# A change to a kernel

A Trainium2 kernel in Tile. Each change is traced through the code before it is run; then its result is given, and at the end why.

## The inputs

From the reference program:

~~~python
D_MODEL = 2048
BATCH = 1
SEQ = 256
DEPTH = 1
DEC_BATCH = 1
DEC_SEQ = 64
PAST_LEN = 256
CHUNK = 64
Q_BLOCK = 128
SB_HEAD_DIM = 128
SB_HEADS = D_MODEL // 256
SB_WIDTH = SB_HEADS * SB_HEAD_DIM
SGU_GROUP_DIM = 128
SGU_GROUPS = D_MODEL // 256
SGU_WIDTH = SGU_GROUPS * SGU_GROUP_DIM
SGU_LEN = 128
D_FF = -(-8 * D_MODEL // (3 * 256)) * 256
IN_COLS = 3 * SB_WIDTH + 2 * SGU_WIDTH + 2 * D_MODEL
EPS = 1e-6
kernel_name = "stickbreak_sgu_hybrid_stream_step"
_drawn_inputs = setup_inputs
def setup_inputs(seed: int = 0) -> dict:
    key = jax.random.key(seed)
    ks = jax.random.split(key, 20)
    f32 = jnp.float32
    n = lambda k, shape, s: (jax.random.normal(k, shape, f32) * s)
    return {
        "x_prompt": n(ks[0], (BATCH, SEQ, D_MODEL), 1.0),
        "x_sample": n(ks[1], (DEC_BATCH, DEC_SEQ, D_MODEL), 1.0),
        "cache_k": n(ks[2], (DEPTH, DEC_BATCH, PAST_LEN, SB_HEADS, SB_HEAD_DIM), 1.0),
        "cache_v": n(ks[3], (DEPTH, DEC_BATCH, PAST_LEN, SB_HEADS, SB_HEAD_DIM), 1.0),
        "norm_mix": 1.0 + n(ks[4], (DEPTH, D_MODEL), 0.02),
        "w_in": n(ks[5], (DEPTH, D_MODEL, IN_COLS), D_MODEL ** -0.5),
        "b_gate": n(ks[6], (DEPTH, 2 * D_MODEL), 0.02),
        "sgu_norm": 1.0 + n(ks[7], (DEPTH, SGU_WIDTH), 0.02),
        "w_spatial": n(ks[8], (DEPTH, SGU_GROUPS, SGU_LEN, SGU_LEN), SGU_LEN ** -0.5),
        "b_spatial": 1.0 + n(ks[9], (DEPTH, SGU_GROUPS, SGU_LEN), 0.1),
        "w_branch_a": n(ks[10], (DEPTH, SB_WIDTH, D_MODEL), SB_WIDTH ** -0.5),
        "w_branch_b": n(ks[11], (DEPTH, SGU_WIDTH, D_MODEL), SGU_WIDTH ** -0.5),
        "w_out": n(ks[12], (DEPTH, D_MODEL, D_MODEL), D_MODEL ** -0.5),
        "norm_ffn": 1.0 + n(ks[13], (DEPTH, D_MODEL), 0.02),
        "w_gate_up": n(ks[14], (DEPTH, D_MODEL, 2 * D_FF), D_MODEL ** -0.5),
        "w_down": n(ks[15], (DEPTH, D_FF, D_MODEL), D_FF ** -0.5),
        "norm_final": 1.0 + n(ks[16], (D_MODEL,), 0.02),
    }
def setup_inputs(seed=0):
    import zlib
    import numpy as np
    out = dict(_drawn_inputs(seed))
    spreads = {}
    factors = {'norm_mix': 2.743, 'b_gate': 8.0, 'sgu_norm': 2.84, 'norm_ffn': 4.174, 'norm_final': 2.903}
    for name, (base, spread) in spreads.items():
        noise = np.random.default_rng([zlib.crc32(name.encode()), seed]).standard_normal(out[name].shape)
        drawn = base * np.exp(spread * noise) if base else spread * noise
        out[name] = __import__('jax').numpy.asarray(drawn.astype(out[name].dtype))
    for name, factor in factors.items():
        out[name] = (out[name] * factor).astype(out[name].dtype)
    return out
~~~

## The kernel

This version passes the check below.

~~~python
from contextlib import ExitStack
import concourse.bass as bass
import concourse.tile as tile
from concourse import mybir
from concourse.masks import make_identity
from concourse._compat import with_exitstack
F32 = mybir.dt.float32
F32R = mybir.dt.float32r
AF = mybir.ActivationFunctionType
ALU = mybir.AluOpType
P = 128
TP = 256
TS = 64
T = TP + TS
D = 2048
KD = D // P
H = 8
HALF = 8
FF = 5632
KF = FF // P
SLICES = ((0, 16), (16, 16), (32, 12))
PAST = 256
EPS = 1e-6
NEG = -1.0e30
QSCALE = 128.0 ** -0.5
WARM = 10
START_BUFS = 8
@with_exitstack
def stream_step(ctx: ExitStack, tc: tile.TileContext, xT, w_in, w_a, w_b, w_out, w_gu, w_down,
                gains, ws_t, bs, ck_t, cv, y_t, k_t, v_t, sv_t):
    nc = tc.nc
    pool = lambda name, bufs=1, **kw: ctx.enter_context(tc.tile_pool(name=name, bufs=bufs, **kw))
    const = pool("const")
    wraw = pool("wraw", 3)
    wsplit = pool("wsplit", 4)
    big = pool("big")
    tmp = pool("tmp", 2)
    psum = pool("psum", space=bass.MemoryType.PSUM)
    def acc():
        return psum.tile([P, 512], F32, tag="acc", bufs=3, name="acc")
    def aux():
        return psum.tile([P, 512], F32, tag="aux", bufs=4, name="aux")
    def aux1():
        return psum.tile([P, 512], F32, tag="aux1", bufs=1, name="aux1")
    state = {"tick": 0}
    later: dict[int, list] = {}
    def at(tick, fn, *a):
        assert tick > state["tick"], (tick, state["tick"])
        later.setdefault(tick, []).append((fn, a))
    def tick():
        state["tick"] += 1
        for fn, a in later.pop(state["tick"], ()):
            fn(*a)
    def weights(src, n, view=lambda t: t):
        raw = wraw.tile([P, HALF * P], F32, tag="raw", name="raw")
        d = nc.sync.dma_start(out=view(raw[:, : n * P]), in_=src)
        if state["tick"] < 4:
            tc.keep_in_program_order(d)
        wh = wsplit.tile([P, HALF * P], F32R, tag="wh", name="wh")
        wl = wsplit.tile([P, HALF * P], F32R, tag="wl", name="wl")
        nc.scalar.copy(out=wh[:, : n * P], in_=raw[:, : n * P])
        nc.vector.tensor_tensor(out=wl[:, : n * P], in0=raw[:, : n * P],
                                in1=wh[:, : n * P].bitcast(F32), op=ALU.subtract)
        return wh, wl
    def product(ps, w, j, x, first, last):
        wh, wl = w
        a, b = wh[:, j * P : (j + 1) * P], wl[:, j * P : (j + 1) * P]
        nc.tensor.matmul(ps[:, :T], a, x[0], start=first, stop=False, skip_group_check=True)
        nc.tensor.matmul(ps[:, :T], a, x[1], start=False, stop=False, skip_group_check=True)
        nc.tensor.matmul(ps[:, :T], b, x[0], start=False, stop=last, skip_group_check=True)
    def block(src, act, on=None):
        ps = acc()
        nk = len(act)
        if on is not None:
            nc.scalar.copy(out=ps[:, :T], in_=on)
        for k0 in range(0, nk, HALF):
            n = min(HALF, nk - k0)
            w = weights(src[:, k0 * P : (k0 + n) * P], n)
            for j in range(n):
                product(ps, w, j, act[k0 + j], on is None and k0 + j == 0, k0 + j == nk - 1)
            tick()
        return ps[:, :T]
    def slot(tag):
        return big.tile([P, T], F32R, tag=tag, bufs=32, name=tag)
    def pair(name):
        return big.tile([P, 2 * T], F32, tag="D", bufs=8, name=name)
    def halves(n, name):
        out, both = [], []
        for i in range(n):
            if i % 2 == 0:
                t = pair(name)
                both.append(t)
            out.append(t[:, i % 2 * T : (i % 2 + 1) * T])
        return out, both
    def split(tag, src):
        hi, lo = slot(tag), slot(tag)
        nc.scalar.copy(out=hi, in_=src)
        nc.vector.tensor_tensor(out=lo, in0=src, in1=hi.bitcast(F32), op=ALU.subtract)
        return hi, lo
    def gained(tag, src, gain):
        hi, lo = slot(tag), slot(tag)
        nc.scalar.activation(out=hi, in_=src, func=AF.Copy, scale=gain)
        nc.vector.scalar_tensor_tensor(out=lo, in0=src, scalar=gain, in1=hi.bitcast(F32),
                                       op0=ALU.mult, op1=ALU.subtract)
        return hi, lo
    def t320(tag, bufs=2, dt=F32):
        return tmp.tile([P, T], dt, tag=tag, bufs=bufs, name=tag)
    const.tile([P, 48], F32, name="margin")
    mones = const.tile([P, P], F32, name="mones")
    tc.keep_in_program_order(nc.gpsimd.memset(mones, -1.0))
    gain = const.tile([P, 88], F32, name="gain")
    nc.scalar.dma_start(out=gain, in_=gains)
    g_mix, g_ffn, g_fin = gain[:, 0:16], gain[:, 16:32], gain[:, 32:48]
    g_sgu, b_gate = gain[:, 48:56], gain[:, 56:88]
    eps_t = const.tile([P, 1], F32, name="eps_t")
    nc.gpsimd.memset(eps_t, EPS)
    mhalf = const.tile([P, T // 32], F32, name="mhalf")
    nc.gpsimd.memset(mhalf, -0.5)
    warm = const.tile([P, 1], F32, name="warm")
    nc.scalar.activation(out=warm, in_=eps_t, func=AF.Square)
    tiny = const.tile([P, 1], F32, name="tiny")
    nc.gpsimd.memset(tiny, 1e-20)
    ident = const.tile([P, P], F32, name="ident")
    make_identity(nc, ident)
    class Norm:
        def __init__(self, name, total, width):
            self.name, self.width = name, width
            self.total, self.part, self.turned = total, t320("ev"), t320("bb")
        def fold(self, n):
            src = self.total if n == 64 else self.part
            dst = self.part if n == 64 else self.turned
            nc.scalar.copy(out=dst[0:n], in_=src[n : 2 * n])
            return lambda: nc.vector.tensor_tensor(out=dst[0:n], in0=src[0:n], in1=dst[0:n], op=ALU.add)
        def root(self):
            c = t320("ev")
            nc.vector.transpose(out=c[0:32], in_=self.turned[0:32])
            ms, col = (const.tile([P, T // 32], F32, tag=t, name=t) for t in ("ms", "root"))
            nc.vector.tensor_reduce(out=ms[0:32], in_=c[0:32].rearrange("t (b p) -> t b p", p=32),
                                    axis=mybir.AxisListType.X, op=ALU.add)
            nc.vector.tensor_scalar(out=ms[0:32], in0=ms[0:32], scalar1=1.0 / self.width, scalar2=EPS,
                                    op0=ALU.mult, op1=ALU.add)
            nc.gpsimd.tensor_tensor(out=col[0:32], in0=ms[0:32], in1=mhalf[0:32], op=ALU.pow)
            self.col = col
        def spread(self):
            for q in range(32, P, 32):
                tc.keep_in_program_order(nc.scalar.copy(out=self.col[q : q + 32], in_=self.col[0:32]))
            r = const.tile([P, T], F32, tag="rms", bufs=2, name=self.name)
            tc.keep_in_program_order(nc.vector.transpose(
                out=r, in_=self.col.unsqueeze(2).broadcast_to([P, T // 32, 32])))
            return r
    def norm(name, total, width):
        r = Norm(name, total, width)
        r.fold(64)()
        r.fold(32)()
        r.root()
        return r
    class Squares:
        def __init__(self, name):
            self.total = const.tile([P, T], F32, tag="total", bufs=2, name=name)
            self.n = 0
        def add(self, src, engine=None):
            if self.n == 0:
                nc.scalar.activation(out=self.total, in_=src, func=AF.Square)
            else:
                sq = t320("sq", 1)
                nc.scalar.activation(out=sq, in_=src, func=AF.Square)
                (engine or nc.gpsimd).tensor_tensor(out=self.total, in0=self.total, in1=sq, op=ALU.add)
            self.n += 1
    w_qkv = w_in[0 : 3 * H].rearrange("(b h) p k -> b p h k", h=H)
    xs = []
    first = [[acc(), acc()], [aux(), aux()], [aux(), aux()]]
    totx = const.tile([P, T], F32, tag="total", bufs=2, name="totx")
    xp = [pair("x") for _ in range(KD // 2)]
    dummy = aux1()
    unit = nc.const_aps.tensor(1.0, [P, P], F32)
    for _ in range(WARM):
        nc.tensor.matmul(dummy[:, :P], unit, unit, start=True, stop=True)
    def load_x(c, n):
        nc.sync.dma_start(out=xp[c // 2].rearrange("p (c t) -> p c t", c=2)[:, c % 2 : c % 2 + n, :],
                          in_=xT[:, c : c + n, :])
    def load_w(b, c, n):
        raw = spool.tile([P, HALF * P], F32, tag="raw0", bufs=START_BUFS, name="raw0")
        nc.sync.dma_start(out=raw[:, : 2 * n * P].rearrange("p (h k) -> p h k", h=2),
                          in_=w_qkv[b, :, 0:2, c * P : (c + n) * P])
        return raw
    def split_w(raw, n, chunks=None):
        w = ws[-1] if chunks and chunks.start else tuple(
            wsplit.tile([P, HALF * P], F32R, tag=t, name=t) for t in ("wh", "wl"))
        r, h, l = (t[:, : 2 * n * P].rearrange("p (h k) -> p h k", h=2) for t in (raw, *w))
        if chunks:
            r, h, l = (t[:, :, chunks.start * P : chunks.stop * P] for t in (r, h, l))
        nc.scalar.copy(out=h, in_=r)
        nc.vector.tensor_tensor(out=l, in0=r, in1=h.bitcast(F32), op=ALU.subtract)
        return w
    def use_w(b, wh, wl, c, n):
        for w, parts, last in ((wh, (0, 1), False), (wl, (0,), True)):
            for j in range(n):
                for h in range(2):
                    for i in parts:
                        nc.tensor.matmul(first[b][h][:, :T], w[:, (h * n + j) * P : (h * n + j + 1) * P],
                                         xs[c + j][i], start=not last and c + j + i == 0,
                                         stop=last and c + j == KD - 1)
    def x_split(c, n):
        for m in range(c, c + n):
            xs.append(gained("A", xp[m // 2][:, m % 2 * T : (m % 2 + 1) * T], g_mix[:, m : m + 1]))
    def squares(c, n):
        for x in xp[c // 2 : (c + n) // 2]:
            if x is xp[0]:
                nc.scalar.activation(out=sqx, in_=x, func=AF.Square)
            else:
                s = spool.tile([P, 2 * T], F32, tag="xx", bufs=1, name="xx")
                nc.scalar.activation(out=s, in_=x, func=AF.Square)
                nc.vector.tensor_tensor(out=sqx, in0=sqx, in1=s, op=ALU.add)
    ENGINES = {mybir.EngineType.SP, mybir.EngineType.Activation, mybir.EngineType.DVE, mybir.EngineType.PE}
    got = {}
    STEPS = ((0, 2), (2, 2), (4, 4), (8, 4), (12, 4))
    with tc.tile_pool(name="start", bufs=1) as spool, tc.manual_schedule(engines=ENGINES):
        sqx = spool.tile([P, 2 * T], F32, name="sqx")
        load_x(0, 2)
        raws = {(0, 0): load_w(0, 0, 2)}
        for b, c in ((1, 0), (2, 0)):
            raws[b, c] = load_w(b, c, 2)
        for i, (c, n) in enumerate(STEPS[1:], 1):
            for m in range(c, c + n, 2):
                load_x(m, 2)
            if c == 8:
                load_x(12, 2)
                load_x(14, 2)
            for b in range(3):
                raws[b, c] = load_w(b, c, n)
            if c == 8:
                break
        for b in range(3):
            raws[b, 12] = load_w(b, 12, 4)
        for c, n in STEPS:
            ws = []
            if c == 0:
                x_split(0, 1)
                ws.append(split_w(raws[0, 0], n, slice(0, 1)))
                x_split(1, 1)
                split_w(raws[0, 0], n, slice(1, 2))
            else:
                x_split(c, n)
                ws.append(split_w(raws[0, c], n))
            if c == 12:
                squares(12, 4)
                nc.vector.tensor_tensor(out=totx, in0=sqx[:, :T], in1=sqx[:, T:], op=ALU.add)
                rx = Norm("rx", totx, D)
            for b, k in ((1, 64), (2, 32)):
                add = rx.fold(k) if c == 12 else lambda: None
                ws.append(split_w(raws[b, c], n))
                add()
            for b in range(3):
                use_w(b, *ws[b], c, n)
            if c in (2, 4, 8):
                squares(0 if c == 2 else c, 4)
            if c == 12:
                rx.root()
    attn = {}
    att_ctx = ExitStack()
    apool = att_ctx.enter_context(tc.tile_pool(name="attn", bufs=1))
    wst = apool.tile([P, H, P], F32, name="wst")
    bsb = apool.tile([P, H, P], F32, name="bsb")
    wso = apool.tile([P, H // 2, P], F32, name="wso")
    nc.gpsimd.memset(wso, 0.0)
    def gate_load():
        tc.keep_in_program_order(nc.sync.dma_start(out=wst.rearrange("p g t -> p (g t)"), in_=ws_t))
        nc.gpsimd.memset(wst[64:128, :, 0:64], 0.0)
        by_pair = ws_t.rearrange("p (g j t) -> j p g t", j=2, t=P)
        for j in range(2):
            r = slice(j * TS, (j + 1) * TS)
            nc.gpsimd.dma_start(out=wso[r, :, r], in_=by_pair[j, 0:TS, :, 0:TS])
    def bias_load():
        tc.keep_in_program_order(
            nc.gpsimd.dma_start(out=bsb.rearrange("p g t -> p (g t)"), in_=bs.to_broadcast([P, H * P])))
    Z, KT = 384, T + PAST
    mdiag = apool.tile([P, P], F32, name="mdiag")
    nc.gpsimd.memset(mdiag, 0.0)
    nc.gpsimd.affine_select(out=mdiag, in_=mdiag, pattern=[[-1, P]], base=0, channel_multiplier=1,
                            compare_op=ALU.is_gt, fill=NEG)
    mown = apool.tile([P, TS], F32, name="mown")
    wown = apool.tile([P, P], F32, name="wown")
    nc.gpsimd.memset(wown, 0.0)
    ROWS = (slice(0, TS), slice(TS, P))
    for r in ROWS:
        nc.gpsimd.tensor_copy(mown[r, :], mdiag[r, r])
    def att_new(p):
        attn[p] = {"q": apool.tile([P, 2, T], F32, tag="q", bufs=2, name="q"),
                   "k": apool.tile([P, 2, KT], F32, tag="k", bufs=2, name="k"),
                   "v": apool.tile([P, 2, T], F32, tag="v", bufs=2, name="v")}
    U16 = mybir.dt.uint16
    def planes(name, n):
        return pair(name)[:, 0:n].bitcast(U16).rearrange("p (w n) -> p w n", w=2)
    def apart(to, src):
        nc.scalar.copy(out=to, in_=src.bitcast(U16).rearrange("p (n w) -> p w n", w=2))
    def turn(src):
        to = planes("turned", src.shape[2])
        flat = lambda t: t.rearrange("p w n -> p (w n)")
        tc.keep_in_program_order(nc.sync.dma_start(
            out=flat(to).rearrange("p (b r) -> p b r", r=P), in_=flat(src), transpose=True))
        return to
    def together(to, src):
        nc.vector.tensor_copy(to.bitcast(U16).rearrange("p (n w) -> p w n", w=2), src)
    def att_keys(p):
        d = (nc.sync if p else nc.gpsimd).dma_start(
            out=attn[p]["k"][:, :, T:KT],
            in_=ck_t[:, 2 * p * PAST : (2 * p + 2) * PAST].rearrange("p (h t) -> p h t", h=2))
        if p:
            tc.keep_in_program_order(d)
    def att_rows(p):
        cvt = attn[p]["cv"] = apool.tile([P, 2, 2, P], F32, tag="cv", name="cv")
        tc.keep_in_program_order(nc.sync.dma_start(out=cvt.rearrange("p i h d -> p i (h d)"),
                                                   in_=cv[:, :, 2 * p * P : (2 * p + 2) * P]))
    def parts(src, engine=None):
        n = src.free_size()
        hi, lo = (slot("B")[:, 0:n] for _ in range(2))
        view = lambda t: t.rearrange("p (j d) -> p j d", j=src.shape[1]) if len(src.shape) == 3 else t
        nc.scalar.copy(out=view(hi), in_=src)
        (engine or nc.vector).tensor_tensor(out=view(lo), in0=src, in1=view(hi.bitcast(F32)), op=ALU.subtract)
        return hi, lo
    THREE = ((0, 0), (0, 1), (1, 0))
    def att_parts(p):
        s = attn[p]
        s["qp"] = parts(s["q"][:, :, P:TP])
        s["kp"] = [parts(s["k"][:, j, 0:TP]) for j in range(2)]
        own = s["qs"] = slot("B")[:, 0 : 4 * TS].rearrange("p (j w t) -> p j w t", j=2, w=2)
        new = s["q"][:, :, TP:T]
        nc.scalar.copy(out=own[:, :, 0], in_=new)
        nc.vector.tensor_tensor(out=own[:, :, 1], in0=new, in1=own[:, :, 0].bitcast(F32), op=ALU.subtract)
    def att_past(p):
        s = attn[p]
        s["ks"] = [parts(s["k"][:, j, TP:KT], nc.gpsimd if p or j == 0 else nc.vector) for j in range(2)]
    def att_scores(p):
        s = attn[p]
        q, k, qp = s["q"], s["k"], s["qp"]
        za, zs = (aux(), aux()), (aux(), aux())
        for j in range(2):
            nc.tensor.matmul(za[j][:, 0:P], q[:, j, 0:P], k[:, j, 0:P], start=True, stop=True)
            for a, b in THREE:
                nc.tensor.matmul(za[j][:, P:Z], qp[a][:, j * P : (j + 1) * P], s["kp"][j][b], start=a + b == 0, stop=a == 1)
        for j in range(2):
            for b in range(2):
                nc.tensor.matmul(zs[j][:, 0 : KT - TP], s["qs"][:, j].rearrange("p w t -> p (w t)"), s["ks"][j][b],
                                 start=b == 0, stop=b == 1)
        z = s["z"] = pair("z0"), pair("z1")[:, 0 : Z + TS]
        for j in range(2):
            diag = [t[:, 0:Z].rearrange("p (i t) -> p i t", i=3)[:, 0:3:2, :] for t in (z[j], za[j])]
            nc.vector.tensor_tensor(out=diag[0], in0=diag[1], in1=mdiag.unsqueeze(1).broadcast_to([P, 2, P]), op=ALU.add)
            nc.vector.tensor_copy(z[j][:, P : 2 * P], za[j][:, P : 2 * P])
        low = t320("mg", 1)
        for j, r in enumerate(ROWS):
            nc.scalar.copy(out=low[r, :], in_=zs[j][ROWS[1 - j], 0:T])
        for j, r in enumerate(ROWS):
            nc.vector.tensor_tensor(out=z[0][r, Z:], in0=zs[j][r, TS : TS + PAST], in1=low[r, TS:], op=ALU.add)
            nc.vector.tensor_tensor(out=z[1][r, Z:], in0=zs[j][r, 0:TS], in1=low[r, 0:TS], op=ALU.add)
        nc.vector.tensor_tensor(out=z[1][:, Z:], in0=z[1][:, Z:], in1=mown, op=ALU.add)
        if p == 0:
            tc.keep_in_program_order(nc.scalar.preload_act_table_set("natural_log_exp_and_others"))
        es = []
        for zz in z:
            e = pair("e")[:, : zz.shape[1]]
            nc.scalar.activation(out=e, in_=zz, func=AF.Abs)
            nc.scalar.activation(out=e, in_=e, func=AF.Exp, scale=-1.0)
            nc.scalar.activation(out=e, in_=e, func=AF.Ln, bias=1.0)
            nc.vector.scalar_tensor_tensor(out=e, in0=zz, scalar=0.0, in1=e, op0=ALU.max, op1=ALU.add)
            es.append(e)
        for j, lo, hi, begin in ((0, 0, P, 0.0), (0, P, Z, 0.0), (1, 0, P, 0.0), (1, P, Z, 0.0),
                                 (1, Z, Z + TS, 0.0), (0, Z, Z + PAST, es[1][:, Z : Z + 1])):
            back = es[j][:, lo:hi][:, ::-1]
            nc.vector.tensor_tensor_scan(out=back, data0=unit[:, 0:1].broadcast_to([P, hi - lo]), data1=back,
                                         initial=begin, op0=ALU.mult, op1=ALU.add)
        for zz, e in zip(z, es):
            nc.vector.tensor_tensor(out=zz, in0=zz, in1=e, op=ALU.subtract)
        nc.scalar.activation(out=z[0], in_=z[0], func=AF.Exp)
        nc.scalar.activation(out=z[1][:, 0:Z], in_=z[1][:, 0:Z], func=AF.Exp)
        for r in ROWS:
            nc.scalar.activation(out=wown[r, r], in_=z[1][r, Z:], func=AF.Exp)
        y = s["wp"] = planes("wp0", 5 * P), planes("wp1", 4 * P)
        apart(y[0], z[0])
        apart(y[1][:, :, 0:Z], z[1][:, 0:Z])
        apart(y[1][:, :, Z:], wown)
    def att_turn(p, what):
        s = attn[p]
        s[what] = [turn(t) for t in ((s["vp"],) if what == "vt" else s["wp"])]
    def att_join(p, what):
        s = attn[p]
        t = s[what]
        if what == "vt":
            av = s["av"] = apool.tile([P, 5 * P], F32, tag="av", name="av")
            together(av, t[0])
            s["ap"] = parts(av[:, 0 : 4 * P].rearrange("p (j d) -> p j d", j=2)[:, :, 0:P])
        else:
            wt = s["wt"] = apool.tile([P, 9 * P], F32, tag="wt", name="wt")
            together(wt[:, 0 : 5 * P], t[0])
            together(wt[:, 5 * P :], t[1])
            s["tp"] = [parts(wt[:, j * 5 * P : j * 5 * P + TP]) for j in range(2)]
    def att_out(p):
        s = attn.pop(p)
        wt, av, cvt = s["wt"], s["av"], s["cv"]
        po = aux1(), aux()
        mm = lambda out, a, b, first, last: nc.tensor.matmul(out, a, b, start=first, stop=last, skip_group_check=True)
        mm(po[0][:, TP : TP + P], av[:, 4 * P :], wt[:, 8 * P :], True, False)
        for j, r in enumerate(ROWS):
            for i in range(2):
                lo = Z + i * P + j * TS
                mm(po[0][:, TP + j * TS : TP + (j + 1) * TS], cvt[:, i, j, :], wt[:, lo : lo + TS], False, i == 1)
        for j in range(2):
            w = wt[:, j * 5 * P : j * 5 * P + Z]
            for a, b in THREE:
                mm(po[j][:, 0:TP], s["ap"][a][:, j * P : (j + 1) * P], s["tp"][j][b], a + b == 0, False)
            mm(po[j][:, P:TP], av[:, (2 * j + 1) * P : (2 * j + 2) * P], w[:, TP:], False, True)
        aT[2 * p] = split("B", po[0][:, 0:T])
        hi, lo = aT[2 * p + 1] = slot("B"), slot("B")
        for r, src in ((slice(0, TP), po[1][:, 0:TP]), (slice(TP, T), po[0][:, T : T + TS])):
            nc.scalar.copy(out=hi[:, r], in_=src)
            nc.vector.tensor_tensor(out=lo[:, r], in0=src, in1=hi[:, r].bitcast(F32), op=ALU.subtract)
    aT: dict[int, tuple] = {}
    def head_out(name, ps, h):
        s = attn[h // 2]
        o = s[name][:, h % 2, 0:T]
        if name == "q":
            nc.vector.scalar_tensor_tensor(out=o, in0=ps, scalar=QSCALE, in1=got["rx"],
                                           op0=ALU.mult, op1=ALU.mult)
        else:
            nc.vector.tensor_tensor(out=o, in0=ps, in1=got["rx"], op=ALU.mult)
            nc.gpsimd.dma_start(out=(k_t if name == "k" else v_t)[h], in_=o)
        if name == "v":
            j = h % 2
            if j == 0:
                s["vp"] = planes("vp", 5 * P)
            apart(s["vp"][:, :, j * TP : (j + 1) * TP], o[:, 0:TP])
            apart(s["vp"][:, :, 4 * P + j * TS : 4 * P + (j + 1) * TS], o[:, TP:T])
    def first_out():
        got["rx"] = rx.spread()
        for name, b in (("q", 0), ("k", 1), ("v", 2)):
            for h in range(2):
                head_out(name, first[b][h][:, :T], h)
    def attend(p, now):
        at(now + 2, att_scores, p)
        at(now + 5, att_turn, p, "vt")
        at(now + 11, att_rows, p)
        at(now + 8, att_join, p, "vt")
        at(now + 12, att_turn, p, "wt")
        at(now + 14, att_join, p, "wt")
        at(now + 16, att_out, p)
    att_new(0)
    at(state["tick"] + 1, first_out)
    at(state["tick"] + 2, att_parts, 0)
    at(state["tick"] + 2, att_keys, 0)
    at(state["tick"] + 3, att_past, 0)
    attend(0, state["tick"] + 2)
    at(state["tick"] + 14, gate_load)
    at(state["tick"] + 16, bias_load)
    for h in range(2, H):
        if h % 2 == 0:
            att_new(h // 2)
            at(state["tick"] + 6, att_keys, h // 2)
            at(state["tick"] + 9, att_past, h // 2)
        for name, b in (("k", 1), ("q", 0), ("v", 2)):
            head_out(name, block(w_in[b * H + h], xs), h)
        if h % 2:
            att_parts(h // 2)
            attend(h // 2, state["tick"])
    sq = Squares("sq_v")
    vs, _ = halves(H, "vs")
    for g in range(H):
        ps = block(w_in[4 * H + g], xs)
        t = t320("ev")
        nc.vector.tensor_tensor(out=t, in0=ps, in1=got["rx"], op=ALU.mult)
        nc.scalar.activation(out=vs[g], in_=t, func=AF.Gelu_apprx_tanh)
        sq.add(vs[g])
    nv = norm("rv", sq.total, H * P)
    us, _ = halves(H, "us")
    bT: dict[int, tuple] = {}
    vplane, vturned, vnat = {}, {}, {}
    def sgu_norm():
        got["rv"] = nv.spread()
    def sgu_gain(p):
        own = apool.tile([P, 2, T], F32, tag="q", bufs=2, name="vown")[:, 0, 0:P]
        for j in range(2):
            g = 2 * p + j
            for out, r in ((vs[g][:, 0:TP], slice(0, TP)), (own[:, j * TS : (j + 1) * TS], slice(TP, T))):
                nc.vector.scalar_tensor_tensor(out=out, in0=vs[g][:, r], scalar=g_sgu[:, g : g + 1],
                                               in1=got["rv"][:, r], op0=ALU.mult, op1=ALU.mult)
            nc.gpsimd.dma_start(out=sv_t[g], in_=own[:, j * TS : (j + 1) * TS])
        y = vplane[p] = planes("vsp", 5 * P)
        for j in range(2):
            apart(y[:, :, j * TP : (j + 1) * TP], vs[2 * p + j][:, 0:TP])
        apart(y[:, :, 4 * P :], own)
    def sgu_turn(p):
        vturned[p] = turn(vplane.pop(p))
    def sgu_join(p):
        t = apool.tile([P, 5 * P], F32, tag="av", name="vsn") if p % 2 else apool.tile([P, 9 * P], F32, tag="wt", name="vsn")
        together(t[:, 0 : 5 * P], vturned.pop(p))
        vnat[p] = t[:, 0 : 5 * P].rearrange("p (i d) -> p i d", i=5)
    def sgu_mix(p):
        vn = vnat.pop(p)
        pg = [aux(), aux()]
        nc.tensor.matmul(pg[0][:, 256:384], vn[:, 4], wso[:, p], start=True, stop=True)
        for i in range(4):
            nc.tensor.matmul(pg[i // 2][:, i % 2 * P : (i % 2 + 1) * P], vn[:, i], wst[:, 2 * p + i // 2, :],
                             start=True, stop=True)
        for j in range(2):
            g = 2 * p + j
            b = t320("bb")
            nc.vector.tensor_tensor(out=b[:, 0:TP].rearrange("p (i t) -> p i t", i=2),
                                    in0=pg[j][:, 0:TP].rearrange("p (i t) -> p i t", i=2),
                                    in1=bsb[:, g : g + 1, :].broadcast_to([P, 2, P]), op=ALU.add)
            nc.vector.tensor_tensor(out=b[:, TP:T], in0=pg[0][:, TP + j * TS : TP + (j + 1) * TS],
                                    in1=bsb[:, g, 0:TS], op=ALU.add)
            nc.vector.tensor_tensor(out=b, in0=b, in1=us[g], op=ALU.mult)
            bT[g] = split("B", b)
    base = state["tick"]
    at(base + 1, sgu_norm)
    for p, mix in enumerate((9, 11, 14, 18)):
        at(base + 1 + 3 * p, sgu_gain, p)
        at(base + 6 + 3 * p, sgu_turn, p)
        at(base + (8, 10, 13, 16)[p], sgu_join, p)
        at(base + mix, sgu_mix, p)
    for g in range(H):
        ps = block(w_in[3 * H + g], xs)
        t = t320("ev")
        nc.vector.tensor_tensor(out=t, in0=ps, in1=got["rx"], op=ALU.mult)
        nc.scalar.activation(out=us[g], in_=t, func=AF.Gelu_apprx_tanh)
    mctx = ExitStack()
    merged = []
    for m in range(KD):
        gate = []
        for i in range(2):
            ps = block(w_in[5 * H + i * KD + m], xs)
            t = t320("ev")
            nc.vector.tensor_tensor(out=t, in0=ps, in1=got["rx"], op=ALU.mult)
            gt = t320(f"gate{i}", 1)
            nc.scalar.activation(out=gt, in_=t, func=AF.Sigmoid, bias=b_gate[:, i * KD + m : i * KD + m + 1])
            gate.append(gt)
        if m == 0:
            att_ctx.close()
            mpool = mctx.enter_context(tc.tile_pool(name="merged", bufs=1))
        ps = block(w_a[m], [aT[h] for h in range(H)])
        t = t320("mg", 1)
        nc.vector.tensor_tensor(out=t, in0=ps, in1=gate[0], op=ALU.mult)
        ps = block(w_b[m], [bT[g] for g in range(H)])
        nc.vector.tensor_tensor(out=gate[1], in0=ps, in1=gate[1], op=ALU.mult)
        nc.vector.tensor_tensor(out=t, in0=t, in1=gate[1], op=ALU.add)
        hi = mpool.tile([P, T], F32R, tag="C", bufs=32, name="mh")
        lo = mpool.tile([P, T], F32R, tag="C", bufs=32, name="ml")
        nc.scalar.copy(out=hi, in_=t)
        nc.vector.tensor_tensor(out=lo, in0=t, in1=hi.bitcast(F32), op=ALU.subtract)
        merged.append((hi, lo))
    (hs, ypair), hg = halves(KD, "h"), []
    sq = Squares("sq_h")
    for m in range(KD):
        x = t320("xr")
        tc.keep_in_program_order(nc.sync.dma_start(out=x, in_=xT[:, m, :]))
        ps = block(w_out[m], merged)
        nc.vector.tensor_tensor(out=hs[m], in0=ps, in1=x, op=ALU.add)
        hg.append(gained("A", hs[m], g_ffn[:, m : m + 1]))
        sq.add(hs[m], nc.vector if m == KD - 1 else None)
    mctx.close()
    nh = norm("rh", sq.total, D)
    at(state["tick"] + 2, lambda: got.update(rh=nh.spread()))
    sqf = Squares("sq_f")
    last = const.tile([P, T], F32, name="last")
    PIECES = (slice(0, P), slice(P, T))
    keep = tc.keep_in_program_order
    for s0, n in SLICES:
        act = []
        pend = []
        def finish(pg, pu):
            t = t320("ev")
            nc.vector.tensor_tensor(out=t, in0=pg, in1=got["rh"], op=ALU.mult)
            nc.scalar.activation(out=t, in_=t, func=AF.Silu)
            u = t320("bb")
            nc.vector.tensor_tensor(out=u, in0=pu, in1=got["rh"], op=ALU.mult)
            nc.vector.tensor_tensor(out=u, in0=u, in1=t, op=ALU.mult)
            act.append(split("B", u))
        for j in range(s0, s0 + n):
            pg = block(w_gu[j], hg)
            pu = block(w_gu[KF + j], hg)
            finish(pg, pu)
        if s0 + n == KF:
            keep(nc.scalar.preload_act_table_set("abs_reciprocal_sqrt_and_small"))
        for m in range(KD):
            end = s0 + n == KF and m == KD - 1
            ps = block(w_down[m][:, s0 * P : (s0 + n) * P], act, hs[m] if end else None)
            if end:
                for r in PIECES:
                    keep(nc.scalar.activation(out=last[:, r], in_=ps[:, r], func=AF.Square))
                keep(nc.vector.tensor_scalar(out=hs[m], in0=ps, scalar1=g_fin[:, m : m + 1], scalar2=None,
                                             op0=ALU.mult))
            else:
                nc.vector.tensor_tensor(out=hs[m], in0=ps, in1=hs[m], op=ALU.add)
            if s0 + n < KF:
                continue
            if m < KD - 1:
                sqf.add(hs[m], nc.vector)
                if m == 0:
                    nc.vector.tensor_scalar(out=sqf.total, in0=sqf.total, scalar1=EPS * D / P, scalar2=None, op0=ALU.add)
                keep(nc.vector.tensor_scalar(out=hs[m], in0=hs[m], scalar1=g_fin[:, m : m + 1], scalar2=None,
                                             op0=ALU.mult))
    inner, outer = PIECES
    COLS = (slice(P, TP), slice(TP, T))
    ps, cols = aux1(), aux()
    keep(nc.tensor.matmul(cols[:, 1:2], mones, tiny, start=True, stop=False, skip_group_check=True))
    for i, t in enumerate((sqf.total, last)):
        keep(nc.tensor.matmul(ps[:, inner], mones, t[:, inner], start=i == 0, stop=i == 1))
        for c, r in enumerate(COLS):
            keep(nc.tensor.matmul(cols[0 : r.stop - r.start, c : c + 1], t[:, r], mones[:, 0:1], start=False,
                                  stop=i == 1, skip_group_check=True))
    near, root, half = const.tile([P, T], F32, tag="rms", bufs=2, name="near"), t320("ev"), t320("bb")
    ms, col = (const.tile([P, 2], F32, name=t) for t in ("mean", "power"))
    x, e = root[:, inner], half[:, inner]
    keep(nc.scalar.activation(out=x, in_=ps[:, inner], func=AF.Abs_reciprocal_sqrt, scale=-1.0 / D))
    keep(nc.scalar.activation(out=e, in_=x, func=AF.Square, scale=(0.5 / D) ** 0.5))
    keep(nc.vector.tensor_scalar(out=ms[:, 0:2], in0=cols[:, 0:2], scalar1=-1.0 / D, scalar2=None, op0=ALU.mult))
    keep(nc.gpsimd.tensor_tensor(out=col[:, 0:2], in0=ms[:, 0:2], in1=mhalf[:, 0:2], op=ALU.pow))
    keep(nc.vector.tensor_tensor(out=e, in0=e, in1=ps[:, inner], op=ALU.mult))
    keep(nc.vector.scalar_tensor_tensor(out=near[:, inner], in0=e, scalar=1.5, in1=x, op0=ALU.add, op1=ALU.mult))
    far = aux()
    awake = acc()
    for _ in range(4):
        keep(nc.tensor.matmul(awake[:, :P], unit, unit, start=True, stop=True))
    for c, r in enumerate(COLS):
        keep(nc.tensor.matmul(far[:, r], col[:, c : c + 1].to_broadcast([P, P]), ident[:, 0 : r.stop - r.start],
                              start=c == 0, stop=c == 1, skip_group_check=True))
    queues = [nc.sync, nc.scalar]
    def times(c, n, t, engine):
        y = ypair[c // 2].rearrange("p (c t) -> p c t", c=2)[:, c % 2 : c % 2 + n, t]
        f = (near if t is inner else far)[:, t].unsqueeze(1).broadcast_to([P, n, t.stop - t.start])
        keep(engine.tensor_tensor(out=y, in0=y, in1=f, op=ALU.mult))
    def store(c, n, t):
        y = ypair[c // 2].rearrange("p (c t) -> p c t", c=2)[:, c % 2 : c % 2 + n, t]
        keep(queues[0].dma_start(out=y_t[:, c : c + n, t], in_=y))
        queues.reverse()
    EARLY, POOLED = 4, 10
    for c, n in ((0, 1), (1, 1), (2, 2)):
        times(c, n, inner, nc.vector)
        store(c, n, inner)
    keep(nc.gpsimd.tensor_copy(col[:, 0:1], hs[EARLY - 1][:, 0:1]))
    for c in range(EARLY, POOLED, 2):
        times(c, 2, inner, nc.gpsimd)
    for c, n in ((0, 1), (1, 1), (2, 2)):
        times(c, n, outer, nc.vector)
        store(c, n, outer)
    for c in range(EARLY, KD, 2):
        if c >= POOLED:
            times(c, 2, inner, nc.vector)
        times(c, 2, outer, nc.vector)
        store(c, 2, slice(0, T))
def _blocks(w):
    k, c = w.shape
    return w.reshape(k // P, P, c // P, P).transpose(2, 1, 0, 3).reshape(c // P, P, k)
def _columns(v):
    return v.reshape(-1, P).T
def kernel(**inputs):
    import numpy as np
    import concourse.bacc as bacc
    from concourse.bass_utils import run_bass_kernel_spmd
    a = {k: np.asarray(v) for k, v in inputs.items()}
    x = np.concatenate([a["x_prompt"][0], a["x_sample"][0]], axis=0)
    arrays = {
        "xT": x.T.reshape(KD, P, T).transpose(1, 0, 2),
        "w_in": _blocks(a["w_in"][0]),
        "w_a": _blocks(a["w_branch_a"][0]),
        "w_b": _blocks(a["w_branch_b"][0]),
        "w_out": _blocks(a["w_out"][0]),
        "w_gu": _blocks(a["w_gate_up"][0]),
        "w_down": _blocks(a["w_down"][0]),
        "gains": np.concatenate([_columns(a[n].reshape(-1)) for n in
                                 ("norm_mix", "norm_ffn", "norm_final", "sgu_norm", "b_gate")], axis=1),
        "ws_t": a["w_spatial"][0].transpose(2, 0, 1).reshape(P, H * P),
        "bs": a["b_spatial"][0].reshape(1, H * P),
        "ck_t": a["cache_k"][0, 0].transpose(2, 1, 0).reshape(P, H * PAST),
        "cv": a["cache_v"][0, 0].reshape(2, P, H * P).transpose(1, 0, 2),
    }
    arrays = {n: np.ascontiguousarray(v) for n, v in arrays.items()}
    outs = {"y_t": (P, KD, T), "k_t": (H, P, T), "v_t": (H, P, T), "sv_t": (H, P, TS)}
    nc = bacc.Bacc("TRN2", target_bir_lowering=False, num_devices=1)
    args = [nc.dram_tensor(n, v.shape, F32, kind="ExternalInput").ap() for n, v in arrays.items()]
    args += [nc.dram_tensor(n, s, F32, kind="ExternalOutput").ap() for n, s in outs.items()]
    with tile.TileContext(nc) as tc:
        stream_step(tc, *args)
    r = run_bass_kernel_spmd(nc, [arrays], core_ids=[0]).results[0]
    def rows(t):
        return np.ascontiguousarray(t.transpose(2, 0, 1))
    y, k, v, sv = rows(r["y_t"].transpose(1, 0, 2)), rows(r["k_t"]), rows(r["v_t"]), rows(r["sv_t"])
    return (
        y[:TP].reshape(1, TP, D), y[TP:].reshape(1, TS, D),
        k[:TP].reshape(1, 1, TP, H, P), v[:TP].reshape(1, 1, TP, H, P),
        k[TP:].reshape(1, 1, TS, H, P), v[TP:].reshape(1, 1, TS, H, P),
        sv.reshape(1, 1, TS, H * P),
    )
~~~

## The check

Each version is built for the chip and then run in the instruction-level simulator with its race detector on. The run must end, and the outputs must be finite and agree with the reference within bounds. A version can fail by a data race, a semaphore race, a deadlock, NaN or inf, wrong values, a read of memory that it has not written, or a refusal by the build. The simulator fills memory that was never written with NaN and refuses most reads of bytes that still belong to an earlier tile. Tile gives a tile its slot at its first write; tiles of one tag take their slots in the order in which the code first writes them, while other ready work may be reordered; a deadlock over slots is found when the kernel is built.

## Change 1, to the kernel above

~~~diff
--- before.py
+++ after.py
@@ -118,8 +118,8 @@
     nc.gpsimd.memset(mhalf, -0.5)
     warm = const.tile([P, 1], F32, name="warm")
     nc.scalar.activation(out=warm, in_=eps_t, func=AF.Square)
-    tiny = const.tile([P, 1], F32, name="tiny")
-    nc.gpsimd.memset(tiny, 1e-20)
+    share = const.tile([P, 1], F32, name="share")
+    nc.gpsimd.memset(share, 1.0 / D)
     ident = const.tile([P, P], F32, name="ident")
     make_identity(nc, ident)
     class Norm:
@@ -579,6 +579,8 @@
             pu = block(w_gu[KF + j], hg)
             finish(pg, pu)
         if s0 + n == KF:
+            ps_end, cols = aux1(), aux()
+            keep(nc.vector.memset(cols[:, 0:2], 0.0))
             keep(nc.scalar.preload_act_table_set("abs_reciprocal_sqrt_and_small"))
         for m in range(KD):
             end = s0 + n == KF and m == KD - 1
@@ -600,21 +602,18 @@
                                              op0=ALU.mult))
     inner, outer = PIECES
     COLS = (slice(P, TP), slice(TP, T))
-    ps, cols = aux1(), aux()
-    keep(nc.tensor.matmul(cols[:, 1:2], mones, tiny, start=True, stop=False, skip_group_check=True))
     for i, t in enumerate((sqf.total, last)):
-        keep(nc.tensor.matmul(ps[:, inner], mones, t[:, inner], start=i == 0, stop=i == 1))
+        keep(nc.tensor.matmul(ps_end[:, inner], mones, t[:, inner], start=i == 0, stop=i == 1))
         for c, r in enumerate(COLS):
-            keep(nc.tensor.matmul(cols[0 : r.stop - r.start, c : c + 1], t[:, r], mones[:, 0:1], start=False,
+            keep(nc.tensor.matmul(cols[0 : r.stop - r.start, c : c + 1], t[:, r], share, start=False,
                                   stop=i == 1, skip_group_check=True))
     near, root, half = const.tile([P, T], F32, tag="rms", bufs=2, name="near"), t320("ev"), t320("bb")
-    ms, col = (const.tile([P, 2], F32, name=t) for t in ("mean", "power"))
+    col = const.tile([P, 2], F32, name="power")
     x, e = root[:, inner], half[:, inner]
-    keep(nc.scalar.activation(out=x, in_=ps[:, inner], func=AF.Abs_reciprocal_sqrt, scale=-1.0 / D))
+    keep(nc.scalar.activation(out=x, in_=ps_end[:, inner], func=AF.Abs_reciprocal_sqrt, scale=-1.0 / D))
     keep(nc.scalar.activation(out=e, in_=x, func=AF.Square, scale=(0.5 / D) ** 0.5))
-    keep(nc.vector.tensor_scalar(out=ms[:, 0:2], in0=cols[:, 0:2], scalar1=-1.0 / D, scalar2=None, op0=ALU.mult))
-    keep(nc.gpsimd.tensor_tensor(out=col[:, 0:2], in0=ms[:, 0:2], in1=mhalf[:, 0:2], op=ALU.pow))
-    keep(nc.vector.tensor_tensor(out=e, in0=e, in1=ps[:, inner], op=ALU.mult))
+    keep(nc.gpsimd.tensor_tensor(out=col[:, 0:2], in0=cols[:, 0:2], in1=mhalf[:, 0:2], op=ALU.pow))
+    keep(nc.vector.tensor_tensor(out=e, in0=e, in1=ps_end[:, inner], op=ALU.mult))
     keep(nc.vector.scalar_tensor_tensor(out=near[:, inner], in0=e, scalar=1.5, in1=x, op0=ALU.add, op1=ALU.mult))
     far = aux()
     awake = acc()
~~~

### Trace

1. The hunks in order.
   - Hunk 1: the const tile `tiny` [P,1], filled with 1e-20, becomes `share` [P,1], filled with 1.0 / D.
   - Hunk 2: in the last slice, before the `w_down` loop, `ps_end, cols = aux1(), aux()` is created and `cols[:, 0:2]` is set to 0.0 by VectorE.
   - Hunk 3a: the old `ps, cols = aux1(), aux()` and the `start=True` matmul of `mones` by `tiny` into `cols[:, 1:2]` go away.
   - Hunk 3b: the row sum goes to `ps_end`, and the column sums use `share` as moving operand in place of `mones[:, 0:1]`.
   - Hunk 3c: the tile `ms` and its VectorE `tensor_scalar` go away. The GpSimd `pow` now takes `in0=cols[:, 0:2]`, and the other reads of `ps` are renamed to `ps_end`.

2. Names and first writes. `share` is written by `nc.gpsimd.memset(share, 1.0 / D)` at the top and read only at the end. A search for `tiny` finds its one former reader, which is removed. `ms` inside `Norm.root` is a local of that method, so removing the outer `ms` does not touch it. `ps_end` and `cols` are bound when `s0 + n == KF`, that is for slice (32, 12), since 32 + 12 = 44 = KF. The earlier slices give 16 and 32 and skip the branch. The loop variable `ps` is rebound by `block` in the `w_down` loop, which is why a separate name is used; every later use at the tail reads `ps_end`. The names close.

3. Slots. Does holding `cols` through sixteen `w_down` blocks starve anything? The tag `aux` has 4 slots. Between the memset and the tail, only `block` runs, and it takes `acc()` with 3 slots. The earlier aux tiles belong to the opening k and v products in `first`, to attention and to `sgu_mix`, whose readers come before in program order. At the tail `far = aux()` needs a second slot. Two of four are held, so there is no cycle. `ps_end` is the `aux1` tile, first written by the first tail matmul after the last `att_out` reader. This closes. In banks, 3 + 4 + 1 = 8 of 2 KiB each, unchanged.

4. Does the zero seed work with `start=False` on all matmuls into `cols`? Trips: i=0 with t=`sqf.total`, c=0, r=(128,256) writes `cols[0:128, 0:1]`; c=1, r=(256,320) writes `cols[0:64, 1:2]`. The trips of i=1 with t=`last` write the same places. The Trainium skill's page on PSUM says that VectorE writes leave the written-bits alone, and that a memset to 0.0 with no `first_mm` matmul gives the same answer whether the bit is set or clear. With a set bit, 0 + first product; with a clear bit, overwrite by the first product, which sets the bit. The second trip then adds. No `start=True` goes into this bank in between, because the bank is held by `cols`. The sums in the written cells are right.

5. Scale and sign. Formerly `mones` gave minus the sum and `ms` multiplied by -1/D, a positive mean. Now `share` is 1/2048 = 2^-11, exact, and the product is the positive mean directly. `sqf.total` carries the added EPS*D/P per partition, which sums over 128 partitions to EPS*D, so the mean holds EPS as before. `ps_end` still uses `mones`, with `scale=-1.0 / D`, as before. The matmul operands are both F32 in SBUF: `t[:, r]` with 128 or 64 columns and `share` with one. This closes for value and dtype.

6. The cells `cols[64:128, 1]`. Formerly the removed matmul wrote all 128 rows of column 1 with -128 * 1e-20, and later matmuls added only to rows 0 to 63. Rows 64 to 127 of column 1 were then 1.28e-18 / 2048 = 6.25e-22 after scaling, and the power -0.5 gave about 4e10, finite. Now these rows hold exactly 0.0 from the memset, and no matmul adds to them. With `mhalf` = -0.5, `pow` of 0.0 is infinity in `col[64:128, 1]`.

7. Does that infinity reach an output? For c=1 the matmul is `far[:, 256:320]` = `col[:, 1:2].to_broadcast([P, P])` transposed times `ident[:, 0:64]`. The contraction runs over all 128 partitions. For each output column, rows 64 to 127 contribute inf * 0, which is NaN. So `far[:, 256:320]` would be NaN, and `times(c, n, outer, ...)` would put it in `y_t`. This is a fault on any schedule, if the kernel runs at all.

8. Operand legality of the changed instruction: `keep(nc.gpsimd.tensor_tensor(out=col[:, 0:2], in0=cols[:, 0:2], in1=mhalf[:, 0:2], op=ALU.pow))`. `cols` comes from `aux()`, which is `psum.tile([P, 512], F32, tag="aux", ...)` in a pool with `space=bass.MemoryType.PSUM`. The instruction is issued on GpSimd by name, not through an engine that the scheduler may choose. The PSUM page of the Trainium skill states that GpSimd has no PSUM read port and that any GpSimd op with a PSUM operand fails the back end's verifier. Could `cols` be an SBUF tile under the same name? The only binding is `ps_end, cols = aux1(), aux()`. The removed `ms` step was the VectorE evacuation from PSUM into SBUF; nothing replaces it. The instruction is illegal at build.

9. The other new instruction, `nc.vector.memset(cols[:, 0:2], 0.0)`, is an fp32 VectorE write to PSUM, legal with 4-byte elements. Its neighbours are the VectorE ops of the last `finish`, on SBUF and on `acc` tiles, in other banks; the readers of `cols` come through the tracked tile, so PE waits for the memset. The remaining readers of `ps_end` are ScalarE and VectorE, both able to read PSUM, with one PSUM input each: `e` is SBUF and `ps_end` is PSUM. These close.

10. Weighing. Two certain faults stand. The zero rows of step 6 lead to NaN through the `ident` matmul, but only at run time. The PSUM operand on GpSimd of step 8 is met earlier, while the kernel is built. Slots, seed, sign and names all close. The forecast is a refusal by the build over the GpSimd `pow` reading `cols`; should the build somehow let it through, NaN in the sample rows of `y_t` would follow.

Verdict before the run: the build refuses it (chance of passing: 2 in 100).

### Result

The version was refused by the build.

~~~text
ValueError: I-16598 (InstTensorTensor): ins[0], tensor 'aux_15721', is in PSUM, which the Pool engine (nc.gpsimd) cannot read or write, and the compiler refuses it. Issue this instruction on nc.vector or nc.scalar, or give it a tensor in SBUF
  line 681, in kernel: stream_step(tc, *args)
  line 615, in stream_step: keep(nc.gpsimd.tensor_tensor(out=col[:, 0:2], in0=cols[:, 0:2], in1=mhalf[:, 0:2], op=ALU.pow))
~~~

## Trying a fix

Step 8 found it: `ins[0]`, tensor 'aux_15721', at line 615 is `cols`, in PSUM, read by the GpSimd `pow`. An SBUF evacuation is missing. Steps 6 and 7 name the next fault, zeros in `cols[64:128, 1]`; a floor in the same instruction cures both.

~~~diff
--- before.py
+++ after.py
@@ -609,9 +609,10 @@
                                   stop=i == 1, skip_group_check=True))
     near, root, half = const.tile([P, T], F32, tag="rms", bufs=2, name="near"), t320("ev"), t320("bb")
-    col = const.tile([P, 2], F32, name="power")
+    ms, col = (const.tile([P, 2], F32, name=t) for t in ("mean", "power"))
     x, e = root[:, inner], half[:, inner]
     keep(nc.scalar.activation(out=x, in_=ps_end[:, inner], func=AF.Abs_reciprocal_sqrt, scale=-1.0 / D))
     keep(nc.scalar.activation(out=e, in_=x, func=AF.Square, scale=(0.5 / D) ** 0.5))
-    keep(nc.gpsimd.tensor_tensor(out=col[:, 0:2], in0=cols[:, 0:2], in1=mhalf[:, 0:2], op=ALU.pow))
+    keep(nc.vector.tensor_scalar(out=ms[:, 0:2], in0=cols[:, 0:2], scalar1=1e-20, scalar2=None, op0=ALU.max))
+    keep(nc.gpsimd.tensor_tensor(out=col[:, 0:2], in0=ms[:, 0:2], in1=mhalf[:, 0:2], op=ALU.pow))
     keep(nc.vector.tensor_tensor(out=e, in0=e, in1=ps_end[:, inner], op=ALU.mult))
     keep(nc.vector.scalar_tensor_tensor(out=near[:, inner], in0=e, scalar=1.5, in1=x, op0=ALU.add, op1=ALU.mult))
~~~

VectorE may read PSUM, so GpSimd now sees only SBUF. The floor leaves real means, at least about 1e-6, unchanged; the 64 empty rows give 1e10, and 1e10 times the zeros of `ident` is 0. The `mean` tile takes the space it had in the passing kernel. The remaining risk is the memset seed under matmuls that all have `start=False`, and the early hold on one of four `aux` slots; both look sound. Chance of passing: 88 in 100.

The patched version passed the check.

The run confirms that the copy into `ms` and the floor together pass; the floor was not tested apart from the copy out of PSUM, and the patched version was not run on a chip. The patch cures the fault, since no GpSimd instruction names a PSUM operand any more. It gives up the removal of `ms` and of its VectorE instruction, while `share` and the zero memset stay. A nonzero seed in `cols[64:128, 1:2]` is another place to mend the empty rows.

## Why change 1 failed

The deciding rule is on the PSUM page of the Trainium skill: GpSimd can neither read nor write PSUM, and the back end's verifier refuses such an operand. Before the change, the VectorE `tensor_scalar` into `ms` protected `pow`. It did two jobs, the factor -1/D and the evacuation of PSUM, and moving the factor into `share` made only the first redundant.

On a chip. The build refuses this version, so no program exists and nothing reaches a chip.

The trace in hindsight. The forecast was right, and step 8 decided it.

Steps 6 and 7 named a second fault, which the failing version never reached because the build stopped first. No run shows it alone. The patched version does not have this fault: `ALU.max` with 1e-20 lifts these rows before `pow`, so their products with the zeros of `ident` vanish. The pass agrees with steps 3, 4 and 5 on slots, zero seed and sign, which the patched version keeps.

To carry over. When a change removes an instruction between a PSUM tile and a GpSimd instruction, check whether it was also the copy out of PSUM. When a seed matmul becomes a memset, check the value left in cells that no later matmul writes but a later instruction, here `pow`, reads.
